# A change to a kernel

A Trainium2 kernel in Tile. Each change is traced through the code before it is run; then its result is given, and at the end why.

## The inputs

From the reference program:

~~~python
D_MODEL = 2048
BATCH = 1
SEQ = 256
DEPTH = 1
N_HEADS = 16
HEAD_DIM = 128
D_LIN = N_HEADS * HEAD_DIM
CONV_QKV = 4
CHUNK = 64
POOL_WINDOWS = (2, 4, 8, 16)
N_POOL_GROUPS = len(POOL_WINDOWS)
D_POOL = D_MODEL
POOL_GROUP_DIM = D_POOL // N_POOL_GROUPS
D_FF = 5632
CONV_FFN = 3
EPS = 1e-6
D_IN_PROJ = 4 * D_LIN + 2 * N_HEADS + D_POOL + 2 * D_MODEL
kernel_name = "hybrid_gdn_pool_convglu_trunk"
_drawn_inputs = setup_inputs
def setup_inputs(seed: int = 0) -> dict:
    key = jax.random.key(seed)
    ks = jax.random.split(key, 20)
    f32 = jnp.float32
    def nrm(k, shape, scale):
        return jax.random.normal(k, shape, f32) * scale
    def gain(k, shape):
        return 1.0 + 0.02 * jax.random.normal(k, shape, f32)
    x = jax.random.normal(ks[0], (BATCH, SEQ, D_MODEL), f32)
    a_init = jax.random.uniform(ks[4], (DEPTH, N_HEADS), f32, 1.0, 16.0)
    dt = jnp.exp(jax.random.uniform(ks[5], (DEPTH, N_HEADS), f32, np.log(1e-3), np.log(1e-1)))
    dt_bias = dt + jnp.log(-jnp.expm1(-dt))
    return {
        "x": x,
        "norm_mix_w": gain(ks[1], (DEPTH, D_MODEL)),
        "w_in": nrm(ks[2], (DEPTH, D_MODEL, D_IN_PROJ), D_MODEL ** -0.5),
        "conv_qkv_w": nrm(ks[3], (DEPTH, CONV_QKV, 3 * D_LIN), CONV_QKV ** -0.5),
        "a_log": jnp.log(a_init),
        "dt_bias": dt_bias,
        "gdn_norm_w": gain(ks[6], (DEPTH, HEAD_DIM)),
        "pool_w": nrm(ks[7], (DEPTH, N_POOL_GROUPS, POOL_GROUP_DIM, POOL_GROUP_DIM), POOL_GROUP_DIM ** -0.5),
        "pool_scale": gain(ks[8], (DEPTH, D_POOL)),
        "w_out": nrm(ks[9], (DEPTH, D_MODEL, D_MODEL), D_MODEL ** -0.5),
        "norm_ffn_w": gain(ks[10], (DEPTH, D_MODEL)),
        "w_up": nrm(ks[11], (DEPTH, D_MODEL, 2 * D_FF), D_MODEL ** -0.5),
        "conv_ffn_w": nrm(ks[12], (DEPTH, CONV_FFN, D_FF), CONV_FFN ** -0.5),
        "conv_ffn_b": nrm(ks[13], (DEPTH, D_FF), 0.02),
        "w_down": nrm(ks[14], (DEPTH, D_FF, D_MODEL), D_FF ** -0.5),
        "norm_final_w": gain(ks[15], (D_MODEL,)),
    }
def setup_inputs(seed=0):
    import zlib
    import numpy as np
    out = dict(_drawn_inputs(seed))
    spreads = {}
    factors = {'norm_mix_w': 3.73,
     'gdn_norm_w': 26.761,
     'pool_scale': 22.147,
     'norm_ffn_w': 15.191,
     'conv_ffn_b': 21.378,
     'norm_final_w': 7.545}
    for name, (base, spread) in spreads.items():
        noise = np.random.default_rng([zlib.crc32(name.encode()), seed]).standard_normal(out[name].shape)
        drawn = base * np.exp(spread * noise) if base else spread * noise
        out[name] = __import__('jax').numpy.asarray(drawn.astype(out[name].dtype))
    for name, factor in factors.items():
        out[name] = (out[name] * factor).astype(out[name].dtype)
    return out
~~~

## The kernel

This version passes the check below. Parts that the changes do not touch are left out, as marked.

~~~python
from contextlib import ExitStack
import concourse.bass as bass
import concourse.tile as tile
from concourse import bass_utils, mybir
from concourse._compat import with_exitstack
F32 = mybir.dt.float32
F32R = mybir.dt.float32r
I32 = mybir.dt.int32
AF = mybir.ActivationFunctionType
ALU = mybir.AluOpType
P = 128
S = 256
D = 2048
NH = 16
KD = D // P
DFF = 5632
KF = DFF // P
EPS = 1e-6
WINDOWS = (2, 4, 8, 16)
PAD = 16
NB = 128 + PAD + 128
C_Q, C_K, C_V, C_Z = 0, 2048, 4096, 6144
C_B, C_P, C_GA, C_GB = 8192, 8224, 10272, 12320
B0 = 32
NR = P // B0
AHEAD = 2
WAIT = 5
@with_exitstack
def kernel_body(
    ctx: ExitStack,
    tc: tile.TileContext,
# ... lines 32 to 40 left out
    w_out: bass.AP,
    norm_ffn_w: bass.AP,
    w_up: bass.AP,
    conv_ffn_w: bass.AP,
    conv_ffn_b: bass.AP,
    w_down: bass.AP,
    norm_final_w: bass.AP,
    out: bass.AP,
):
    nc = tc.nc
    mm = nc.tensor.matmul
    cpool = ctx.enter_context(tc.tile_pool(name="cpool", bufs=1))
    big = ctx.enter_context(tc.tile_pool(name="big", bufs=1))
    wpool = ctx.enter_context(tc.tile_pool(name="wpool", bufs=3))
    dpool = ctx.enter_context(tc.tile_pool(name="dram", bufs=2, space=bass.MemoryType.DRAM))
    psm = ctx.enter_context(tc.tile_pool(name="psm", bufs=2, space=bass.MemoryType.PSUM))
    psg = ctx.enter_context(tc.tile_pool(name="psg", bufs=4, space=bass.MemoryType.PSUM))
    cnt = [0]
    def nm(s):
        cnt[0] += 1
        return f"{s}_{cnt[0]}"
    def pg(shape=(P, 512)):
        return psg.tile(list(shape), F32, tag="g", name=nm("psg"))
    def cols(w, base, nk):
        return [w[c * 256 : (c + 1) * 256, base : base + 512].rearrange("(k p) f -> p k f", p=P)
                for c in range(nk // 2)]
    srcs = []
    for g in range(4):
        for base in (C_K, C_Q, C_V, C_P, C_GB):
            srcs += cols(w_in[0], base + 512 * g, KD)
            if g == 0 and base == C_K:
                srcs += [w_in[0, c * 1024 : (c + 1) * 1024, C_B : C_B + P].rearrange("(k p) f -> p k f", p=P)
                         for c in range(2)]
        srcs += cols(pool_w[0, g], 0, 4)
        for base in (C_Z, C_GA):
            srcs += cols(w_in[0], base + 512 * g, KD)
    for c in range(4):
        srcs += cols(w_out[0], 512 * c, KD)
    for c in range(DFF // 512):
        srcs += cols(w_up[0], 512 * c, KD) + cols(w_up[0], DFF + 512 * c, KD)
    down = [cols(w_down[0], 512 * c, KF) for c in range(4)]
    srcs += [down[c][kp] for kp in range(KF // 2) for c in range(4)]
    made = []
    taken = [0]
    def weights():
        begin(taken[0] + AHEAD + 1)
        taken[0] += 1
        return made[taken[0] - 1]
    def begin(n):
        while len(made) < min(len(srcs), n):
            src = srcs[len(made)]
            shape = list(src.shape)
            raw = wpool.tile(shape, F32, tag="raw", name=nm("raw"), bufs=4)
            nc.sync.dma_start(raw, src)
            hi = wpool.tile(shape, F32R, tag="whi", name=nm("whi"))
            nc.scalar.copy(hi, raw)
            if shape[1] == 8:
                lo = None
                nc.vector.tensor_tensor(hi[:, :, 32:64], raw[:, :, 0:32], hi[:, :, 0:32].bitcast(F32),
                                        op=ALU.subtract)
            else:
                lo = wpool.tile(shape, F32R, tag="wlo", name=nm("wlo"))
                nc.vector.tensor_tensor(lo, raw, hi.bitcast(F32), op=ALU.subtract)
            made.append((hi, lo))
    side_work = [iter(())]
    def side():
        next(side_work[0], None)
    def drain():
        for _ in side_work[0]:
            pass
    def pm():
        return psm.tile([P, 2, 512], F32, tag="m", name=nm("psm"))
    later = []
    def gemm_a(lh, ll, nk):
        ps = pm()
        for c in range(nk // 2):
            if c == 1:
                while later:
                    later.pop(0)()
            hi, lo = weights()
            for kk in range(2):
                k = 2 * c + kk
                for t in range(2):
                    mm(ps[:, t, :], lh(k, t), hi[:, kk, :], start=(k == 0), stop=False)
                    mm(ps[:, t, :], ll(k, t), hi[:, kk, :], start=False, stop=False)
                    mm(ps[:, t, :], lh(k, t), lo[:, kk, :], start=False, stop=(k == nk - 1))
                side()
        return ps
    banks = [0]
    def gemm_b(rhl, nk):
        banks[0] ^= 1
        if banks[0]:
            pair = [pm(), pm()]
            ps = [pair[f // 2][:, f % 2].rearrange("p (a s) -> p a s", a=2) for f in range(4)]
        else:
            ps = [pg([P, 2, S]) for f in range(4)]
        for c in range(nk // 2):
            hi, lo = weights()
            for f in range(4):
                fs = slice(f * P, (f + 1) * P)
                for kk in range(2):
                    k = 2 * c + kk
                    mm(ps[f], hi[:, kk, fs], rhl(k), start=(k == 0), stop=False, skip_group_check=True)
                    mm(ps[f][:, 1, :], lo[:, kk, fs], rhl(k)[:, 0, :], start=False, stop=(k == nk - 1),
                       skip_group_check=True)
        return ps
    def merged(ps, dst):
        for f in range(4):
            low_half = fp.tile([P, S], F32, tag="lh", bufs=3, name=nm("lh"))
            nc.scalar.copy(low_half, ps[f][:, 1, :])
            nc.vector.tensor_tensor(dst[:, f, :], ps[f][:, 0, :], low_half, op=ALU.add)
        return dst
    def turned(src):
        out = []
        for f2 in range(2):
            pt = pg([P, 2, S])
            for ff in range(2):
                f = 2 * f2 + ff
                for t in range(2):
                    nc.tensor.transpose(pt[:, ff, t * P : (t + 1) * P], src[:, t, f * P : (f + 1) * P], ident)
            out.append(pt)
        return out
    ones = cpool.tile([P, P], F32, name="ones")
    nc.gpsimd.memset(ones, 1.0)
    ident = cpool.tile([P, P], F32, name="ident")
    nc.gpsimd.affine_select(ident, ones, pattern=[[-1, P]], compare_op=ALU.is_equal, fill=0.0, base=0,
                            channel_multiplier=1)
    epsx = cpool.tile([P, 2], F32, name="epsx")
    nc.gpsimd.memset(epsx, -0.5)
    def mtile(i, shape, dt, name):
        return big.tile(shape, dt, tag=f"m{i}", name=name)
    mix = tc.tile_pool(name="mix", bufs=1)
    mp = mix.__enter__()
    nmrows = mp.tile([KD, P], F32, tag="w1", name="nmrows")
    nc.scalar.dma_start(nmrows, norm_mix_w[0].rearrange("(r p) -> r p", p=P))
    x0 = []
    for c in range(4):
        xc = mtile(c, [P, 2, 512], F32, f"x0_{c}")
        nc.sync.dma_start(xc, x[0, :, c * 512 : (c + 1) * 512].rearrange("(t p) d -> p t d", p=P))
        x0.append(xc)
        begin(2 * c + 2)
    nmw = cpool.tile([P, KD], F32, name="nmw")
    pv = pg()
    nc.tensor.transpose(pv[:, :KD], nmrows, ident[:KD, :KD])
    nc.vector.tensor_copy(nmw, pv[:, :KD])
    xhl = big.tile([P, KD, 2, S], F32R, tag="xhl", name="xhl")
    xhi, xlo = xhl[:, :, 0, :], xhl[:, :, 1, :]
    for k2 in range(KD // 2):
        pt = pg([P, 2, S])
        for kk in range(2):
            k = 2 * k2 + kk
            for t in range(2):
                nc.tensor.transpose(pt[:, kk, t * P : (t + 1) * P], x0[k // 4][:, t, (k % 4) * P : (k % 4 + 1) * P],
                                    ident)
        for kk in range(2):
            k = 2 * k2 + kk
            nc.scalar.activation(xhi[:, k, :], pt[:, kk, :], AF.Copy, scale=nmw[:, k : k + 1])
            nc.vector.scalar_tensor_tensor(xlo[:, k, :], pt[:, kk, :], nmw[:, k : k + 1], xhi[:, k, :].bitcast(F32),
                                           op0=ALU.mult, op1=ALU.subtract)
    def xh(k, t):
        return xhi[:, k, t * P : (t + 1) * P]
    def xl(k, t):
        return xlo[:, k, t * P : (t + 1) * P]
    ps_k0 = gemm_a(xh, xl, KD)
    NV = 16 + KF
    V_FFN, V_CB = 0, 16
    vrows = mp.tile([NV, P], F32, tag="th", name="vrows")
    for off, n, src in ((V_FFN, 16, norm_ffn_w), (V_CB, KF, conv_ffn_b)):
        nc.scalar.dma_start(vrows[off : off + n, :], src[0].rearrange("(r p) -> r p", p=P))
    cqrows = mp.tile([96, 2, P], F32, tag="cy", bufs=2, name="cqrows")
    nc.scalar.dma_start(cqrows, conv_qkv_w.rearrange("o j (r p) -> (o j r) p", p=P)
                        .rearrange("(a q) p -> q a p", a=2))
    cfrows = mp.tile([66, 2, P], F32, tag="cy", bufs=2, name="cfrows")
    nc.scalar.dma_start(cfrows, conv_ffn_w.rearrange("o j (r p) -> (o j r) p", p=P)
                        .rearrange("(a q) p -> q a p", a=2))
    alb = cpool.tile([P, NH], F32, name="alb")
    nc.scalar.dma_start(alb, a_log[0].partition_broadcast(P))
    dtb = cpool.tile([P, NH], F32, name="dtb")
    nc.scalar.dma_start(dtb, dt_bias[0].partition_broadcast(P))
    vec = cpool.tile([P, NV], F32, name="vec")
    pv = pg()
    nc.tensor.transpose(pv[:, :NV], vrows, ident[:NV, :NV])
    nc.vector.tensor_copy(vec, pv[:, :NV])
    cqw = cpool.tile([P, 192], F32, name="cqw")
    pv = pg()
    for a in range(2):
        nc.tensor.transpose(pv[:, a * 96 : (a + 1) * 96], cqrows[:, a, :], ident[:96, :96])
    nc.vector.tensor_scalar(cqw, pv[:, :192], 0.5, None, op0=ALU.mult)
    cfw = cpool.tile([P, 132], F32, name="cfw")
    pv = pg()
    for a in range(2):
        nc.tensor.transpose(pv[:, a * 66 : (a + 1) * 66], cfrows[:, a, :], ident[:66, :66])
    nc.vector.tensor_copy(cfw, pv[:, :132])
    def scales(g):
        psb = mp.tile([P, 512], F32, tag="psb", name=nm("psb"))
        nc.scalar.dma_start(psb, pool_scale[0, 512 * g : 512 * g + 512].partition_broadcast(P))
        nc.gpsimd.tensor_scalar(psb, psb, 0.5, None, op0=ALU.mult)
        return psb
    gwb = mp.tile([P, P], F32, name="gwb")
    nc.scalar.dma_start(gwb, gdn_norm_w[0].partition_broadcast(P))
    def rstd_rows(ssq, dst):
        ms = cpool.tile([P, 2], F32, name=nm("ms"))
        nc.vector.tensor_scalar(ms, ssq, 1.0 / D, EPS, op0=ALU.mult, op1=ALU.add)
        rs = cpool.tile([P, 2], F32, name=nm("rs"))
        nc.gpsimd.tensor_tensor(rs, ms, epsx, op=ALU.pow)
        if dst is None:
            return rs
        pr = pg()
        for t in range(2):
            dg = cpool.tile([P, P], F32, tag="diag", bufs=2, name=nm("diag"))
            nc.vector.tensor_scalar(dg, ident, rs[:, t : t + 1], None, op0=ALU.mult)
            mm(pr[:, t * P : (t + 1) * P], ones, dg, start=True, stop=True)
        nc.vector.tensor_copy(dst, pr[:, :S])
        return rs
    ssq4 = cpool.tile([P, 2, 4], F32, tag="ssq4", name="ssq4a")
    for c in range(4):
        for t in range(2):
            junk = cpool.tile([P, 512], F32, tag="sqj", name=nm("junk"))
            nc.scalar.activation(junk, x0[c][:, t, :], AF.Square, accum_out=ssq4[:, t, c : c + 1])
    ssq = cpool.tile([P, 2], F32, name="ssq")
    nc.vector.tensor_reduce(ssq, ssq4, axis=mybir.AxisListType.X, op=ALU.add)
    rs1 = rstd_rows(ssq, None)
    rsh = cpool.tile([P, 2], F32, name="rsh")
    nc.vector.tensor_scalar(rsh, rs1, 0.5, None, op0=ALU.mult)
    rsq = cpool.tile([P, 2], F32, name="rsq")
    nc.vector.tensor_scalar(rsq, rs1, 0.25, None, op0=ALU.mult)
    tri = mp.tile([P, P], F32, name="tri")
    nc.gpsimd.affine_select(tri, ones, pattern=[[1, P]], compare_op=ALU.is_ge, fill=0.0, base=0,
                            channel_multiplier=-1)
    low = mp.tile([P, P], F32, name="low")
    nc.gpsimd.affine_select(low, ones, pattern=[[-1, P]], compare_op=ALU.is_gt, fill=0.0, base=0,
                            channel_multiplier=1)
    onesr = mp.tile([P, P], F32R, name="onesr")
    nc.vector.tensor_copy(onesr, ones)
    lowr = mp.tile([P, P], F32R, name="lowr")
    nc.vector.tensor_copy(lowr, low)
    def same_block(b, name, tag):
        e = mp.tile([P, P // b, b], F32, tag=tag, name=name)
        o3 = ones.rearrange("p (n b) -> p n b", b=b)
        nc.gpsimd.affine_select(e, o3, pattern=[[-b, P // b], [0, b]], compare_op=ALU.is_ge, fill=0.0,
                                base=0, channel_multiplier=1)
        nc.gpsimd.affine_select(e, e, pattern=[[b, P // b], [0, b]], compare_op=ALU.is_ge, fill=0.0,
                                base=b - 1, channel_multiplier=-1)
        return e
    eb = same_block(B0, "eb", "eb")
    idb = mp.tile([P, 8, B0], F32, name="idb")
    for cq in range(4):
        pr = slice(32 * cq, 32 * cq + 32)
        nc.gpsimd.affine_select(idb[pr], ones[pr, 0:1].unsqueeze(2).to_broadcast([32, 8, B0]),
                                pattern=[[-1, 8], [1, B0]], compare_op=ALU.is_equal, fill=0.0, base=-8 * cq,
                                channel_multiplier=0)
    tio = mp.tile([P, PAD], F32, name="tio")
    nc.gpsimd.iota(tio, pattern=[[1, PAD]], base=1, channel_multiplier=0, allow_small_or_imprecise_dtypes=True)
    icnt = mp.tile([P, 4, PAD], F32, name="icnt")
    for g, w in enumerate(WINDOWS):
        nc.vector.tensor_scalar(icnt[:, g, :], tio, float(w), None, op0=ALU.min)
    nc.vector.reciprocal(icnt, icnt)
    id2 = mp.tile([64, 32], F32, name="id2")
    nc.vector.tensor_tensor(id2, ident[:64, 0:32], ident[:64, 32:64], op=ALU.add)
    pba = pg([P, 2, S])
    for c in range(2):
        hi, lo = weights()
        for kk in range(8):
            k = 8 * c + kk
            mm(pba, hi[:, kk, :], xhl[:, k], start=(k == 0), stop=(k == KD - 1))
    bat = mp.tile([64, 2, S], F32, tag="u", name="bat")
    nc.vector.tensor_copy(bat, pba[:64])
    pbt = pg([P, 2, 32])
    for t in range(2):
        for a in range(2):
            mm(pbt[:, t, :], bat[:, a, t * P : (t + 1) * P], id2, start=(a == 0), stop=(a == 1))
    bas = mp.tile([P, 2, 32], F32, name="bas")
    for t in range(2):
        nc.vector.tensor_scalar(bas[:, t, :], pbt[:, t, :], rs1[:, t : t + 1], None, op0=ALU.mult)
    beta = mp.tile([P, 2, NH], F32, name="beta")
    nc.scalar.activation(beta, bas[:, :, 0:NH], AF.Tanh, scale=0.5)
    nc.vector.tensor_scalar(beta, beta, 0.5, 0.5, op0=ALU.mult, op1=ALU.add)
    av = mp.tile([P, 2, NH], F32, name="av")
    nc.vector.tensor_tensor(av, bas[:, :, NH : 2 * NH], dtb.unsqueeze(1).to_broadcast([P, 2, NH]), op=ALU.add)
    na = mp.tile([P, 2, NH], F32, name="na")
    nc.vector.tensor_scalar(na, av, -1.0, None, op0=ALU.mult)
    nc.vector.tensor_tensor(na, na, av, op=ALU.min)
    uu = mp.tile([P, 2, NH], F32, name="uu")
    nc.scalar.activation(uu, na, AF.Exp)
    s1 = mp.tile([P, 2, NH], F32, name="s1")
    nc.vector.tensor_scalar(s1, uu, 2.0, None, op0=ALU.add)
    nc.vector.reciprocal(s1, s1)
    nc.vector.tensor_tensor(s1, s1, uu, op=ALU.mult)
    s2 = mp.tile([P, 2, NH], F32, name="s2")
    nc.vector.tensor_tensor(s2, s1, s1, op=ALU.mult)
    lp = mp.tile([P, 2, NH], F32, name="lp")
    nc.vector.tensor_scalar(lp, s2, 2.0 / 19.0, 2.0 / 17.0, op0=ALU.mult, op1=ALU.add)
    for n in (15, 13, 11, 9, 7, 5, 3, 1):
        nc.vector.tensor_tensor(lp, lp, s2, op=ALU.mult)
        nc.vector.tensor_scalar(lp, lp, 2.0 / n, None, op0=ALU.add)
    nc.vector.tensor_tensor(lp, lp, s1, op=ALU.mult)
    nc.vector.tensor_scalar(av, av, 0.0, None, op0=ALU.max)
    nc.vector.tensor_tensor(lp, lp, av, op=ALU.add)
    ea = mp.tile([P, NH], F32, name="ea")
    nc.scalar.activation(ea, alb, AF.Exp)
    nc.vector.tensor_scalar(ea, ea, -1.0, None, op0=ALU.mult)
    glog = mp.tile([P, 2, NH], F32, name="glog")
    nc.vector.tensor_tensor(glog, lp, ea.unsqueeze(1).to_broadcast([P, 2, NH]), op=ALU.mult)
    ghi = mp.tile([P, 2, NH], F32R, name="ghi")
    nc.vector.tensor_copy(ghi, glog)
    glo = mp.tile([P, 2, NH], F32, name="glo")
# ... lines 347 to 349 left out
    tail = mp.tile([P, NH], F32, name="tail")
    nc.vector.tensor_copy(tail, psd)
    bands = mp.tile([P, 4, NB], F32, name="bands")
# ... lines 353 to 364 left out
    half = mp.tile([P, 2, 1], F32, name="half")
# ... lines 366 to 368 left out
    def evict(ps):
        e = mp.tile([P, 2, 512], F32, tag="ev", bufs=1, name=nm("ev"))
        for t in range(2):
            nc.scalar.activation(e[:, t, :], ps[:, t, :], AF.Copy, scale=rs1[:, t : t + 1])
        return e
    def conv_silu(e, kind, g, dst):
        pts = turned(e)
        y = mp.tile([P, 4, S], F32, tag="cy", bufs=2, name=nm("cy"))
        for f in range(4):
            r = kind * 16 + 4 * g + f
            gs = pts[f // 2][:, f % 2, :]
            def w(j):
                return cqw[:, j * 48 + r : j * 48 + r + 1]
            nc.scalar.activation(y[:, f, :], gs, AF.Copy, scale=w(3))
# ... lines 383 to 386 left out
        th = mp.tile([P, 4, S], F32, tag="th", name=nm("th"))
        nc.scalar.activation(th, y, AF.Tanh)
        nc.vector.scalar_tensor_tensor(dst, th, 1.0, y, op0=ALU.add, op1=ALU.mult)
    def gdn(g, kq, vT, res):
        ga0 = mp.tile([P, 4, 512], F32, tag="ga0", name=nm("ga0"))
        ga1 = mp.tile([P, 4, 256], F32, tag="ga1", name=nm("ga1"))
        vt = mp.tile([P, 2, 4, P], F32, tag="vt", name=nm("vt"))
        ssk = mp.tile([P, 2, 4], F32, tag="ssk", name=nm("ssk"))
        nk = mp.tile([P, 2, 4], F32, tag="nk", name=nm("nk"))
        sj = mp.tile([P, 2, 4], F32, tag="sj", name=nm("sj"))
        dec0 = mp.tile([P, 4, S], F32, tag="dec0", name=nm("dec0"))
        dec1 = mp.tile([P, 4, P], F32, tag="dec1", name=nm("dec1"))
        for hp in range(2):
            h0 = 2 * hp
            rx = []
            for part, gp in (("h", ghi.bitcast(F32)), ("l", glo)):
                r0 = mp.tile([P, 2, P], F32R, tag="r0" + part, name=nm("r0"))
                r1 = mp.tile([P, 2, P], F32R, tag="r1" + part, name=nm("r1"))
# ... lines 405 to 427 left out
        for hp in range(2):
# ... lines 429 to 431 left out
            for h in (h0, h0 + 1):
# ... lines 433 to 436 left out
                jk = mp.tile([P, P], F32, tag="jk", name=nm("jk"))
# ... lines 438 to 446 left out
            for h in (h0, h0 + 1):
# ... lines 448 to 456 left out
                yield
        def lt(h, t):
            return ga0[:, h, 0:P] if t == 0 else ga1[:, h, 0:P]
        cd = mp.tile([P, 2, 2, 2, B0], F32, tag="cd", name=nm("cd"))
# ... lines 461 to 464 left out
        cdd = dpool.tile([8, P, B0], F32, tag="cdd", name=nm("cdd"))
        nc.sync.dma_start(cdd.rearrange("q p i -> p q i"), cd.rearrange("p a t i c -> p (a t i) c"))
        lb = mp.tile([P, B0, B0], F32, tag="T", name=nm("lb"))
# ... lines 468 to 472 left out
        tb = mp.tile([P, 8, B0], F32, tag="tb", name=nm("tb"))
        tmp = mp.tile([P, 8, B0], F32, tag="tmp", name=nm("tmp"))
# ... lines 475 to 482 left out
        tbd = dpool.tile([32, 4, 8 * B0], F32, tag="tbd", name=nm("tbd"))
        for cq in range(4):
            nc.sync.dma_start(tbd[:, cq], tb[32 * cq : 32 * cq + 32].rearrange("p c i -> p (c i)"))
        tct = mp.tile([P, 8, B0], F32, tag="r1l", name=nm("tct"))
# ... lines 487 to 496 left out
        tcm = mp.tile([P, 8, B0], F32, tag="r1h", name=nm("tcm"))
        nc.vector.transpose(tcm.rearrange("p q c -> p (q c)"), tct.rearrange("p q c -> p (q c)"))
        Ta = mp.tile([P, 8, P], F32, tag="T", name=nm("T"))
        TTa = mp.tile([P, 8, P], F32, tag="TT", name=nm("TT"))
# ... lines 501 to 508 left out
        T = [Ta[:, 4 * hp : 4 * hp + 4].rearrange("p (t i) c -> p t i c", t=2) for hp in range(2)]
        TT = [TTa[:, 4 * hp : 4 * hp + 4].rearrange("p (t i) c -> p t i c", t=2) for hp in range(2)]
        pairs = [(slice(o, o + 32), slice(o + 32, o + 64)) for o in (0, 64)]
        U = []
        for hp in range(2):
# ... lines 514 to 517 left out
            u = mp.tile([P, 2, 2, 32], F32, tag="U", bufs=2, name=nm("U"))
# ... lines 519 to 531 left out
        lo, up = slice(0, 64), slice(64, 128)
        U = []
        for hp in range(2):
# ... lines 535 to 537 left out
            u = mp.tile([P, 2, 2, 64], F32, tag="U", bufs=2, name=nm("U"))
# ... lines 539 to 547 left out
        w1 = mp.tile([P, 4, P], F32, tag="w1", name=nm("w1"))
        w2 = mp.tile([P, 4, P], F32, tag="w2", name=nm("w2"))
# ... lines 550 to 554 left out
        pr = pg([P, 4, P])
# ... lines 556 to 577 left out
        ro = mp.tile([P, 2, 4], F32, tag="ro", name=nm("ro"))
        so = mp.tile([P, 2, 4], F32, tag="so", name=nm("so"))
        for t in range(2):
            o2 = mp.tile([P, 4, P], F32, tag="dec1", name=nm("o2"))
# ... lines 582 to 589 left out
        on = mp.tile([P, 2, 4, P], F32, tag="dec0", name=nm("on"))
# ... lines 591 to 594 left out
    for g in range(4):
        kq = mp.tile([P, 4, 2, S], F32, tag="kq", bufs=1, name=nm("kq"))
        vT = mp.tile([P, 4, S], F32, tag="vT", bufs=1, name=nm("vT"))
        for kind, dst in ((1, kq[:, :, 0, :]), (0, kq[:, :, 1, :]), (2, vT)):
            if kind == 2:
                res = []
                later.append(lambda g=g, kq=kq, vT=vT, res=res: side_work.__setitem__(0, gdn(g, kq, vT, res)))
            ps = ps_k0 if kind == 1 and g == 0 else gemm_a(xh, xl, KD)
            e = evict(ps)
            later.append(lambda e=e, kind=kind, g=g, dst=dst: conv_silu(e, kind, g, dst))
        win = WINDOWS[g]
        psb = scales(g)
        ps = gemm_a(xh, xl, KD)
        e = evict(ps)
        phi = mtile(g, [P, 4, S], F32R, nm("phi"))
        plo = mtile(4 + g, [P, 4, S], F32R, nm("plo"))
        def pooled(e=e, g=g, phi=phi, plo=plo):
            for f2 in range(2):
                pt = pg([P, 2, S])
                for ff in range(2):
                    fs = slice((2 * f2 + ff) * P, (2 * f2 + ff + 1) * P)
                    mm(pt[:, ff, P:S], e[:, 1, fs], bands[:, g, P + PAD : NB], start=True, stop=False,
                       skip_group_check=True)
                    mm(pt[:, ff, 0 : P + PAD], e[:, 0, fs], bands[:, g, 0 : P + PAD], start=False, stop=True,
                       skip_group_check=True)
                fs = slice(2 * f2, 2 * f2 + 2)
                nc.scalar.copy(phi[:, fs, :], pt)
                nc.vector.tensor_tensor(plo[:, fs, :], pt, phi[:, fs, :].bitcast(F32), op=ALU.subtract)
        later.append(pooled)
        def gate(ps, tag):
            th = mp.tile([P, 2, 512], F32, tag=tag, name=nm("gate"))
            for t in range(2):
                nc.scalar.activation(th[:, t, :], ps[:, t, :], AF.Tanh, scale=rsh[:, t : t + 1])
            return th
        tb = gate(gemm_a(xh, xl, KD), "th")
        ps = gemm_a(lambda k, t: phi[:, k, t * P : (t + 1) * P], lambda k, t: plo[:, k, t * P : (t + 1) * P], 4)
        yb = mp.tile([P, 2, 512], F32, tag="yb", name=nm("yb"))
        nc.vector.tensor_tensor(yb, ps, psb.unsqueeze(1).to_broadcast([P, 2, 512]), op=ALU.mult)
        nc.vector.scalar_tensor_tensor(yb, tb, 1.0, yb, op0=ALU.add, op1=ALU.mult)
        ps = gemm_a(xh, xl, KD)
        sz = mp.tile([P, 2, 512], F32, tag="sz", name=nm("sz"))
        nc.vector.scalar_tensor_tensor(sz, gate(ps, "th"), 1.0, ps, op0=ALU.add, op1=ALU.mult)
        ta = gate(gemm_a(xh, xl, KD), "th")
        nc.vector.scalar_tensor_tensor(sz, ta, 1.0, sz, op0=ALU.add, op1=ALU.mult)
        sz4 = sz.rearrange("p t (h d) -> p (t h) d", h=4)
        nc.vector.tensor_tensor(sz4, sz4, gwb.unsqueeze(1).to_broadcast([P, 8, P]), op=ALU.mult)
        drain()
        nc.vector.tensor_tensor(sz, res[0].rearrange("p t h d -> p t (h d)"), sz, op=ALU.mult)
        nc.vector.tensor_tensor(sz, sz, yb, op=ALU.add)
        mh = mtile(g, [P, 4, S], F32R, f"mhi{g}")
        ml = mtile(4 + g, [P, 4, S], F32R, f"mlo{g}")
        mhi.append(mh)
        mlo.append(ml)
        def mixed(sz=sz, mh=mh, ml=ml):
            for f2, pt in enumerate(turned(sz)):
                fs = slice(2 * f2, 2 * f2 + 2)
                nc.scalar.copy(mh[:, fs, :], pt)
                nc.vector.tensor_tensor(ml[:, fs, :], pt, mh[:, fs, :].bitcast(F32), op=ALU.subtract)
        later.append(mixed)
    while later:
        later.pop(0)()
    mix.__exit__(None, None, None)
    def at(tiles):
        return lambda k, t: tiles[k // 4][:, k % 4, t * P : (t + 1) * P]
    fp = ctx.enter_context(tc.tile_pool(name="ffn", bufs=1))
    xt = fp.tile([P, 2, D], F32, name="xt")
    nc.scalar.dma_start(xt, x[0].rearrange("(t p) d -> p t d", p=P))
    fhl = big.tile([P, KD, 2, S], F32R, tag="xhl", name="fhl")
    fhi, flo = fhl[:, :, 0, :], fhl[:, :, 1, :]
    ssq4 = cpool.tile([P, 2, 4], F32, tag="ssq4", name="ssq4b")
    for c in range(4):
        ps = gemm_a(at(mhi), at(mlo), KD)
        xs = xt[:, :, c * 512 : (c + 1) * 512]
        nc.vector.tensor_tensor(xs, xs, ps, op=ALU.add)
        for t in range(2):
            jk = cpool.tile([P, 512], F32, tag="sqj", name=nm("sqj"))
            nc.scalar.activation(jk, xs[:, t, :], AF.Square, accum_out=ssq4[:, t, c : c + 1])
        for k2 in range(2):
            pt = pg([P, 2, S])
            for kk in range(2):
                k = 4 * c + 2 * k2 + kk
                for t in range(2):
                    nc.tensor.transpose(pt[:, kk, t * P : (t + 1) * P], xt[:, t, k * P : (k + 1) * P], ident)
            for kk in range(2):
                k = 4 * c + 2 * k2 + kk
                nw = vec[:, V_FFN + k : V_FFN + k + 1]
                nc.scalar.activation(fhi[:, k, :], pt[:, kk, :], AF.Copy, scale=nw)
                nc.vector.scalar_tensor_tensor(flo[:, k, :], pt[:, kk, :], nw, fhi[:, k, :].bitcast(F32),
                                               op0=ALU.mult, op1=ALU.subtract)
    ssq2 = cpool.tile([P, 2], F32, name="ssq2")
    nc.vector.tensor_reduce(ssq2, ssq4, axis=mybir.AxisListType.X, op=ALU.add)
    rb2 = cpool.tile([P, S], F32, tag="rb", name="rb2")
    rstd_rows(ssq2, rb2)
    hhi = []
    hlo = []
    rb2b = rb2.unsqueeze(1).to_broadcast([P, 4, S])
    for c in range(DFF // 512):
        ps = gemm_b(lambda k: fhl[:, k], KD)
        gs = fp.tile([P, 4, S], F32, tag="gs", bufs=2, name=nm("gs"))
        nc.vector.tensor_tensor(gs, merged(ps, gs), rb2b, op=ALU.mult)
        y = fp.tile([P, 4, S], F32, tag="y", name=nm("y"))
        for f in range(4):
            r = 4 * c + f
            nc.vector.tensor_scalar(y[:, f, :], gs[:, f, :], cfw[:, 2 * KF + r : 2 * KF + r + 1],
                                    vec[:, V_CB + r : V_CB + r + 1], op0=ALU.mult, op1=ALU.add)
            for j in (1, 0):
                s = 2 - j
                nc.vector.scalar_tensor_tensor(y[:, f, s:], gs[:, f, : S - s], cfw[:, j * KF + r : j * KF + r + 1],
                                               y[:, f, s:], op0=ALU.mult, op1=ALU.add)
        nc.scalar.activation(y, y, AF.Gelu)
        nc.gpsimd.tensor_tensor(y, y, rb2b, op=ALU.mult)
        ps = gemm_b(lambda k: fhl[:, k], KD)
        nc.vector.tensor_tensor(gs, merged(ps, gs), y, op=ALU.mult)
        if c < 4:
            hh = mtile(c, [P, 4, S], F32R, f"hhi{c}")
            hl = mtile(4 + c, [P, 4, S], F32R, f"hlo{c}")
        else:
            hh = fp.tile([P, 4, S], F32R, name=f"hhi{c}")
            hl = fp.tile([P, 4, S], F32R, name=f"hlo{c}")
        nc.scalar.copy(hh, gs)
        nc.vector.tensor_tensor(hl, gs, hh.bitcast(F32), op=ALU.subtract)
        hhi.append(hh)
        hlo.append(hl)
    nfin = big.tile([P, D], F32, tag="xhl", name="nfin")
    nc.scalar.dma_start(nfin, norm_final_w.partition_broadcast(P))
    acc = [[pg() for t in range(2)] for c in range(2)]
    for c in range(2):
        ps = pm()
        acc.append([ps[:, t, :] for t in range(2)])
    lh, ll = at(hhi), at(hlo)
    def down_part(kp, c, t, hi, lo):
        for kk in range(2):
            k = 2 * kp + kk
            mm(acc[c][t], lh(k, t), hi[:, kk, :], start=(k == 0), stop=False)
            mm(acc[c][t], ll(k, t), hi[:, kk, :], start=False, stop=False)
            mm(acc[c][t], lh(k, t), lo[:, kk, :], start=False, stop=(k == KF - 1))
    LAST = KF // 2 - 1
    for kp in range(LAST + 1):
        for c in range(4 if kp < LAST else 1):
            w = weights()
            for t in range(2):
                down_part(kp, c, t, *w)
    ws = [weights() for c in range(3)]
    ssq5 = cpool.tile([P, 2, 4], F32, name="ssq5")
    for t in range(2):
        for c in range(1, 4):
            down_part(LAST, c, t, *ws[c - 1])
        for c in range(4):
            xs = xt[:, t, c * 512 : (c + 1) * 512]
            nc.vector.tensor_tensor(xs, xs, acc[c][t], op=ALU.add)
            jk = cpool.tile([P, 512], F32, tag="sqj", name=nm("sqj"))
            nc.scalar.activation(jk, xs, AF.Square, accum_out=ssq5[:, t, c : c + 1])
        rs = cpool.tile([P, 1], F32, name=nm("rs"))
        nc.vector.tensor_reduce(rs, ssq5[:, t, :], axis=mybir.AxisListType.X, op=ALU.add)
        nc.vector.tensor_scalar(rs, rs, 1.0 / D, EPS, op0=ALU.mult, op1=ALU.add)
        nc.gpsimd.tensor_tensor(rs, rs, epsx[:, 0:1], op=ALU.pow)
        for c in (2, 3):
            xs = xt[:, t, c * 512 : (c + 1) * 512]
            nc.vector.tensor_tensor(xs, xs, nfin[:, c * 512 : (c + 1) * 512], op=ALU.mult)
        for c in (0, 2, 1, 3):
            xs = xt[:, t, c * 512 : (c + 1) * 512]
            if c < 2:
                nc.vector.scalar_tensor_tensor(xs, xs, rs, nfin[:, c * 512 : (c + 1) * 512],
                                               op0=ALU.mult, op1=ALU.mult)
            else:
                nc.scalar.activation(xs, xs, AF.Copy, scale=rs)
            nc.sync.dma_start(out[0, t * P : (t + 1) * P, c * 512 : (c + 1) * 512], xs)
_INS = ["x", "norm_mix_w", "w_in", "conv_qkv_w", "a_log", "dt_bias", "gdn_norm_w", "pool_w", "pool_scale",
        "w_out", "norm_ffn_w", "w_up", "conv_ffn_w", "conv_ffn_b", "w_down", "norm_final_w"]
_OUTS = [((1, 256, 2048), "float32")]
def kernel(**inputs):
# ... lines 766 to 769 left out
    from concourse.bass_utils import run_bass_kernel_spmd as _run
    nc = _bacc.Bacc("TRN2", target_bir_lowering=False, num_devices=1)
    arrays, args = {}, []
    for name in _INS:
# ... lines 774 to 777 left out
        args.append(nc.dram_tensor(f"in_{name}_dram", a.shape, _mybir.dt.from_np(a.dtype), kind="ExternalInput").ap())
    for i, (shape, dtype) in enumerate(_OUTS):
        dt = _mybir.dt.from_np(_np.dtype(dtype))
        args.append(nc.dram_tensor(f"out_{i}_dram", shape, dt, kind="ExternalOutput").ap())
    with _tile.TileContext(nc, schedule_with_timeline_sim=True) as tc:
        kernel_body(tc, *args)
    r = _run(nc, [arrays], core_ids=[0])
    got = tuple(r.results[0][f"out_{i}_dram"] for i in range(len(_OUTS)))
    return got[0]
~~~

## The check

Each version is built for the chip and then run in the instruction-level simulator with its race detector on. The run must end, and the outputs must be finite and agree with the reference within bounds. A version can fail by a data race, a semaphore race, a deadlock, NaN or inf, wrong values, a read of memory that it has not written, or a refusal by the build. The simulator fills memory that was never written with NaN and refuses most reads of bytes that still belong to an earlier tile. Tile gives a tile its slot at its first write; tiles of one tag take their slots in the order in which the code first writes them, while other ready work may be reordered; a deadlock over slots is found when the kernel is built. The race detector takes semaphore waits and drains, with what follows from them, as order. Queue order serves between TensorE's matmuls and transposes, except in the row-tile case below; on another engine it does not order a compute instruction's write after an earlier compute instruction's read, whatever the distance. It also counts as data races, when nothing orders them, two engines on one PSUM bank and 32-partition quadrant, reads included; two matmuls from different row tiles of one tiling mode into one bank and quadrant; and two Pool instructions in which different Q7 cores both read or both write the same 16 partitions, the cores being counted from each operand's start partition. A wait on an engine's compute instruction covers its earlier compute instructions. Most reads of SBUF or PSUM bytes last written under another tensor's name are refused, padding included.

## Change 1, to the kernel above

~~~diff
--- before.py
+++ after.py
@@ -126,30 +126,6 @@
                     mm(ps[:, t, :], lh(k, t), lo[:, kk, :], start=False, stop=(k == nk - 1))
                 side()
         return ps
-    banks = [0]
-    def gemm_b(rhl, nk):
-        banks[0] ^= 1
-        if banks[0]:
-            pair = [pm(), pm()]
-            ps = [pair[f // 2][:, f % 2].rearrange("p (a s) -> p a s", a=2) for f in range(4)]
-        else:
-            ps = [pg([P, 2, S]) for f in range(4)]
-        for c in range(nk // 2):
-            hi, lo = weights()
-            for f in range(4):
-                fs = slice(f * P, (f + 1) * P)
-                for kk in range(2):
-                    k = 2 * c + kk
-                    mm(ps[f], hi[:, kk, fs], rhl(k), start=(k == 0), stop=False, skip_group_check=True)
-                    mm(ps[f][:, 1, :], lo[:, kk, fs], rhl(k)[:, 0, :], start=False, stop=(k == nk - 1),
-                       skip_group_check=True)
-        return ps
-    def merged(ps, dst):
-        for f in range(4):
-            low_half = fp.tile([P, S], F32, tag="lh", bufs=3, name=nm("lh"))
-            nc.scalar.copy(low_half, ps[f][:, 1, :])
-            nc.vector.tensor_tensor(dst[:, f, :], ps[f][:, 0, :], low_half, op=ALU.add)
-        return dst
     def turned(src):
         out = []
         for f2 in range(2):
@@ -202,35 +178,24 @@
     def xl(k, t):
         return xlo[:, k, t * P : (t + 1) * P]
     ps_k0 = gemm_a(xh, xl, KD)
-    NV = 16 + KF
-    V_FFN, V_CB = 0, 16
-    vrows = mp.tile([NV, P], F32, tag="th", name="vrows")
-    for off, n, src in ((V_FFN, 16, norm_ffn_w), (V_CB, KF, conv_ffn_b)):
-        nc.scalar.dma_start(vrows[off : off + n, :], src[0].rearrange("(r p) -> r p", p=P))
+    vrows = mp.tile([KD, P], F32, tag="th", name="vrows")
+    nc.scalar.dma_start(vrows, norm_ffn_w[0].rearrange("(r p) -> r p", p=P))
     cqrows = mp.tile([96, 2, P], F32, tag="cy", bufs=2, name="cqrows")
     nc.scalar.dma_start(cqrows, conv_qkv_w.rearrange("o j (r p) -> (o j r) p", p=P)
-                        .rearrange("(a q) p -> q a p", a=2))
-    cfrows = mp.tile([66, 2, P], F32, tag="cy", bufs=2, name="cfrows")
-    nc.scalar.dma_start(cfrows, conv_ffn_w.rearrange("o j (r p) -> (o j r) p", p=P)
                         .rearrange("(a q) p -> q a p", a=2))
     alb = cpool.tile([P, NH], F32, name="alb")
     nc.scalar.dma_start(alb, a_log[0].partition_broadcast(P))
     dtb = cpool.tile([P, NH], F32, name="dtb")
     nc.scalar.dma_start(dtb, dt_bias[0].partition_broadcast(P))
-    vec = cpool.tile([P, NV], F32, name="vec")
+    vec = cpool.tile([P, KD], F32, name="vec")
     pv = pg()
-    nc.tensor.transpose(pv[:, :NV], vrows, ident[:NV, :NV])
-    nc.vector.tensor_copy(vec, pv[:, :NV])
+    nc.tensor.transpose(pv[:, :KD], vrows, ident[:KD, :KD])
+    nc.vector.tensor_copy(vec, pv[:, :KD])
     cqw = cpool.tile([P, 192], F32, name="cqw")
     pv = pg()
     for a in range(2):
         nc.tensor.transpose(pv[:, a * 96 : (a + 1) * 96], cqrows[:, a, :], ident[:96, :96])
     nc.vector.tensor_scalar(cqw, pv[:, :192], 0.5, None, op0=ALU.mult)
-    cfw = cpool.tile([P, 132], F32, name="cfw")
-    pv = pg()
-    for a in range(2):
-        nc.tensor.transpose(pv[:, a * 66 : (a + 1) * 66], cfrows[:, a, :], ident[:66, :66])
-    nc.vector.tensor_copy(cfw, pv[:, :132])
     def scales(g):
         psb = mp.tile([P, 512], F32, tag="psb", name=nm("psb"))
         nc.scalar.dma_start(psb, pool_scale[0, 512 * g : 512 * g + 512].partition_broadcast(P))
@@ -238,19 +203,11 @@
         return psb
     gwb = mp.tile([P, P], F32, name="gwb")
     nc.scalar.dma_start(gwb, gdn_norm_w[0].partition_broadcast(P))
-    def rstd_rows(ssq, dst):
+    def rstd_rows(ssq):
         ms = cpool.tile([P, 2], F32, name=nm("ms"))
         nc.vector.tensor_scalar(ms, ssq, 1.0 / D, EPS, op0=ALU.mult, op1=ALU.add)
         rs = cpool.tile([P, 2], F32, name=nm("rs"))
         nc.gpsimd.tensor_tensor(rs, ms, epsx, op=ALU.pow)
-        if dst is None:
-            return rs
-        pr = pg()
-        for t in range(2):
-            dg = cpool.tile([P, P], F32, tag="diag", bufs=2, name=nm("diag"))
-            nc.vector.tensor_scalar(dg, ident, rs[:, t : t + 1], None, op0=ALU.mult)
-            mm(pr[:, t * P : (t + 1) * P], ones, dg, start=True, stop=True)
-        nc.vector.tensor_copy(dst, pr[:, :S])
         return rs
     ssq4 = cpool.tile([P, 2, 4], F32, tag="ssq4", name="ssq4a")
     for c in range(4):
@@ -259,7 +216,7 @@
             nc.scalar.activation(junk, x0[c][:, t, :], AF.Square, accum_out=ssq4[:, t, c : c + 1])
     ssq = cpool.tile([P, 2], F32, name="ssq")
     nc.vector.tensor_reduce(ssq, ssq4, axis=mybir.AxisListType.X, op=ALU.add)
-    rs1 = rstd_rows(ssq, None)
+    rs1 = rstd_rows(ssq)
     rsh = cpool.tile([P, 2], F32, name="rsh")
     nc.vector.tensor_scalar(rsh, rs1, 0.5, None, op0=ALU.mult)
     rsq = cpool.tile([P, 2], F32, name="rsq")
@@ -677,42 +634,58 @@
                     nc.tensor.transpose(pt[:, kk, t * P : (t + 1) * P], xt[:, t, k * P : (k + 1) * P], ident)
             for kk in range(2):
                 k = 4 * c + 2 * k2 + kk
-                nw = vec[:, V_FFN + k : V_FFN + k + 1]
+                nw = vec[:, k : k + 1]
                 nc.scalar.activation(fhi[:, k, :], pt[:, kk, :], AF.Copy, scale=nw)
                 nc.vector.scalar_tensor_tensor(flo[:, k, :], pt[:, kk, :], nw, fhi[:, k, :].bitcast(F32),
                                                op0=ALU.mult, op1=ALU.subtract)
     ssq2 = cpool.tile([P, 2], F32, name="ssq2")
     nc.vector.tensor_reduce(ssq2, ssq4, axis=mybir.AxisListType.X, op=ALU.add)
-    rb2 = cpool.tile([P, S], F32, tag="rb", name="rb2")
-    rstd_rows(ssq2, rb2)
+    rs2 = rstd_rows(ssq2)
+    def fh(k, t):
+        return fhi[:, k, t * P : (t + 1) * P]
+    def fl(k, t):
+        return flo[:, k, t * P : (t + 1) * P]
     hhi = []
     hlo = []
-    rb2b = rb2.unsqueeze(1).to_broadcast([P, 4, S])
+    moved = [fp.tile([P, 2, 512], F32, name=f"mv{j}") for j in (1, 2)]
+    for j in (1, 2):
+        nc.gpsimd.memset(moved[j - 1][0:j, 0, :], 0.0)
+    def gate_conv(gt, taps):
+        for m, j in ((gt, 2), (moved[0], 1), (moved[1], 0)):
+            nc.vector.tensor_tensor(m, m, taps[:, j, :].unsqueeze(1).to_broadcast([P, 2, 512]), op=ALU.mult)
+        nc.vector.tensor_tensor(gt, gt, taps[:, 3, :].unsqueeze(1).to_broadcast([P, 2, 512]), op=ALU.add)
+        for m in moved:
+            nc.vector.tensor_tensor(gt, gt, m, op=ALU.add)
+        nc.scalar.activation(gt, gt, AF.Gelu)
+    def hidden(gt, hh, hl):
+        for f2, pt in enumerate(turned(gt)):
+            fs = slice(2 * f2, 2 * f2 + 2)
+            nc.scalar.copy(hh[:, fs, :], pt)
+            nc.vector.tensor_tensor(hl[:, fs, :], pt, hh[:, fs, :].bitcast(F32), op=ALU.subtract)
     for c in range(DFF // 512):
-        ps = gemm_b(lambda k: fhl[:, k], KD)
-        gs = fp.tile([P, 4, S], F32, tag="gs", bufs=2, name=nm("gs"))
-        nc.vector.tensor_tensor(gs, merged(ps, gs), rb2b, op=ALU.mult)
-        y = fp.tile([P, 4, S], F32, tag="y", name=nm("y"))
-        for f in range(4):
-            r = 4 * c + f
-            nc.vector.tensor_scalar(y[:, f, :], gs[:, f, :], cfw[:, 2 * KF + r : 2 * KF + r + 1],
-                                    vec[:, V_CB + r : V_CB + r + 1], op0=ALU.mult, op1=ALU.add)
-            for j in (1, 0):
-                s = 2 - j
-                nc.vector.scalar_tensor_tensor(y[:, f, s:], gs[:, f, : S - s], cfw[:, j * KF + r : j * KF + r + 1],
-                                               y[:, f, s:], op0=ALU.mult, op1=ALU.add)
-        nc.scalar.activation(y, y, AF.Gelu)
-        nc.gpsimd.tensor_tensor(y, y, rb2b, op=ALU.mult)
-        ps = gemm_b(lambda k: fhl[:, k], KD)
-        nc.vector.tensor_tensor(gs, merged(ps, gs), y, op=ALU.mult)
+        ps = gemm_a(fh, fl, KD)
+        gt = fp.tile([P, 2, 512], F32, tag="gs", name=nm("gs"))
+        for t in range(2):
+            nc.scalar.activation(gt[:, t, :], ps[:, t, :], AF.Copy, scale=rs2[:, t : t + 1])
+        for j in (1, 2):
+            nc.scalar.dma_start(moved[j - 1][j:P], gt[0 : P - j])
+            nc.scalar.dma_start(moved[j - 1][0:j, 1, :], gt[P - j : P, 0, :])
+        taps = fp.tile([P, 4, 512], F32, tag="taps", name=nm("taps"))
+        for j in range(3):
+            nc.sync.dma_start(taps[:, j, :], conv_ffn_w[0, j, 512 * c : 512 * c + 512].partition_broadcast(P))
+        nc.sync.dma_start(taps[:, 3, :], conv_ffn_b[0, 512 * c : 512 * c + 512].partition_broadcast(P))
+        later.append(lambda gt=gt, taps=taps: gate_conv(gt, taps))
+        ps = gemm_a(fh, fl, KD)
+        for t in range(2):
+            nc.vector.scalar_tensor_tensor(gt[:, t, :], ps[:, t, :], rs2[:, t : t + 1], gt[:, t, :],
+                                           op0=ALU.mult, op1=ALU.mult)
         if c < 4:
             hh = mtile(c, [P, 4, S], F32R, f"hhi{c}")
             hl = mtile(4 + c, [P, 4, S], F32R, f"hlo{c}")
         else:
             hh = fp.tile([P, 4, S], F32R, name=f"hhi{c}")
             hl = fp.tile([P, 4, S], F32R, name=f"hlo{c}")
-        nc.scalar.copy(hh, gs)
-        nc.vector.tensor_tensor(hl, gs, hh.bitcast(F32), op=ALU.subtract)
+        later.append(lambda gt=gt, hh=hh, hl=hl: hidden(gt, hh, hl))
         hhi.append(hh)
         hlo.append(hl)
     nfin = big.tile([P, D], F32, tag="xhl", name="nfin")
@@ -730,6 +703,9 @@
             mm(acc[c][t], lh(k, t), lo[:, kk, :], start=False, stop=(k == KF - 1))
     LAST = KF // 2 - 1
     for kp in range(LAST + 1):
+        if kp == 1:
+            while later:
+                later.pop(0)()
         for c in range(4 if kp < LAST else 1):
             w = weights()
             for t in range(2):
~~~

### Trace

1. Hunks, in order.
- `gemm_b` and `merged` go: fewer users of the `psm` and `psg` tags, and tag `lh` disappears.
- `vrows` shrinks to [16, 128], `vec` to [128, 16]; `cfrows`, `cfw` and their two PSUM transposes go; `cy` loses one early tile.
- `rstd_rows` loses its `dst` branch: `diag`, `rb` and one `pg()` go.
- The FFN head takes `nw = vec[:, k : k + 1]`, `rs2`, and readers `fh`, `fl`.
- New `moved` (two [128, 2, 512] tiles), memsets, `gate_conv`, `hidden`.
- The chunk loop uses `gemm_a` twice, shifts rows by DMA, loads `taps`, and defers work through `later`.
- The down loop empties `later` at `kp == 1`.

2. Vector constants. `vrows` is 16 rows of 128; `ident[:KD, :KD]` is 16 by 16; `pv[:, :KD]` is 128 by 16. `norm_ffn_w` was at columns 0 to 15 of the old `vec` (`V_FFN = 0`), so `vec[:, k : k + 1]` is the same column. No printed line still reads `cfw`, `V_CB`, `rb2` or `gemm_b`. Closed.

3. Does `rs2` have the right layout? `ssq2` is [128, 2], token t*128+p. `gemm_a` gives `ps[:, t, :]` with tokens on partitions, so `scale=rs2[:, t : t + 1]` is per token. The old code multiplied gate and value by the same factor laid along the free axis. `rs2` is written by GpSimd from SBUF operands, under its own name. Closed.

4. Weight order. `srcs` holds, for each chunk c, 8 blocks of the gate columns `512 * c` and then 8 at `DFF + 512 * c`. Each `gemm_a(fh, fl, KD)` takes 16 // 2 = 8. Chunk 0 takes gate then value, chunk 10 likewise, and `down` follows. All are 2-row blocks, so `lo` is a tile and not `None`. `fh(k, t)` reads `fhi[:, k, ...]`, [128, 128], as `xh` does. Each bank starts once, at k == 0, and takes 16 k-steps of three products. Closed.

5. Are the rows shifted properly? For j = 1, `moved[0][1:P]` takes `gt[0:127]` at both t, and `moved[0][0:1, 1, :]` takes `gt[127:128, 0, :]`. For j = 2, `moved[1][2:P]` takes `gt[0:126]`, and rows 0 and 1 of t = 1 take rows 126 and 127 of t = 0. The remaining bytes, rows 0 to j-1 at t = 0, come from `memset(moved[j - 1][0:j, 0, :], 0.0)`. All bytes of `moved` are therefore written under its name before `gate_conv` reads them.

6. `gate_conv` multiplies `moved` in place. On chunk 1 the DMAs refill everything except the zero rows, and zero times a finite tap remains zero. Middle chunk 5 and last chunk 10 are the same. Tap 2 goes with the unshifted row, tap 1 with shift 1, tap 0 with shift 2, as the removed loop had (`s = 2 - j`). Bias `taps[:, 3, :]` is added, then Gelu. Values agree.

7. Are operands and order sound? All `gate_conv` operands are SBUF starting at partition 0. The last `scalar_tensor_tensor` has one PSUM tensor, `ps`, and one SBUF tensor, `gt`. The DMAs read `gt` before `gate_conv` overwrites it; Tile tracks that write-after-read, and the same for refilling `moved` and for `taps` with one slot. Closed.

8. When does deferred work run? Chunk 0: `gate_conv(0)` is appended after the first `gemm_a` and runs at c == 1 of the second; the value product then multiplies `gt`. `hidden(0)` is appended, and runs at c == 1 of chunk 1's first `gemm_a`, before chunk 1's `gt` is first written, so the single `gs` slot turns over. Chunk 10: `hidden(9)` runs in its first `gemm_a`, `gate_conv(10)` in its second, and `hidden(10)` is appended with no `gemm_a` left. It stays in `later` until `kp == 1` of the down loop.

9. Is `hidden(10)` early enough for its readers? `hhi[10]` holds k = 40 to 43, read at kp = 20 and 21. By code order it is written before those reads. The operand order is right.

10. Which PSUM banks can `hidden(10)` use? It calls `turned(gt)`, which calls `pg([P, 2, S])` twice: tag `g` of `psg`, `bufs=4`, one 2 KiB bank each. Before the loop stands `acc = [[pg() for t in range(2)] for c in range(2)]`: four tiles of that tag. The other two column groups come from two `pm()` tiles of two banks, both slots of `psm`. So 4 + 4 = 8 banks, all eight the Trainium skill's PSUM page gives per partition.

11. Are the four `acc` tiles already holding slots by then? At kp = 0, c runs 0 to 3 and t 0 to 1; `down_part(0, c, t, ...)` writes `acc[c][t]` with `start=(k == 0)`. All four `g` tiles are first written at kp = 0, ahead of `turned` at kp = 1 in code order. First writes within one tag follow code order, so reordering cannot let `hidden(10)` in front of them.

12. When does any of the four become free? The last reader of `acc[c][t]` is `nc.vector.tensor_tensor(xs, xs, acc[c][t], op=ALU.add)`, after the down product has reached k = 43. For c = 0 that means kp = 21, and every accumulator takes kp = 20 with `lh(40, t)`. Those matmuls read `hhi[10]` and `hlo[10]`, written only by `hidden(10)`.

13. The cycle closes: the transposes of `hidden(10)` wait for a `g` slot; the slot waits for the last read of an `acc` tile; that read waits for the matmuls at k = 40 to 43; those wait for `hh` and `hl`, which wait for the transposes. `turned` has no alternative pool. The old code formed `hh` without PSUM transposes at this point, so it had no such wait.

14. Does space fail first? In the FFN phase `fp` has `xt` 16384, `moved` 8192, `gs` 4096, `taps` 8192 and fourteen hidden tiles 57344, in all 94208 bytes. `big` has 32768 + 8 × 4096 = 65536, and `wpool` 16384 + 12288 + 12288 = 40960. Sum 200704. `cpool` is about 4.6 KB: `ones`, `ident`, `sqj` 2048, `cqw` 768 and small tiles. That makes about 205300 against roughly 212992, more than 5 KiB spare. The mix phase only shrinks.

15. Forecast. The arithmetic, shifts, zero rows and SBUF hazards close. The one fault is the deferred last `hidden`, placed after all `g` slots are taken by accumulators that need its result. It holds on every schedule because the first writes of the tag are fixed in code order, and it should surface as a slot deadlock while the kernel is built.

Verdict before the run: it deadlocks (chance of passing: 3 in 100).

### Result

The version deadlocked.

~~~text
DeadlockException: Deadlock detected!
Tile psg_1903_10995 (needed by I-10996, InstMatmult from kernel.py::136) is waiting for a slot of tag 'g' of pool 'psg' (bufs=4); all of that tag's slots are held by psg_1885_10917, psg_1886_10918, psg_1887_10919, psg_1888_10920.
Tile whi_2137_12397 (needed by I-12398, InstTensorCopy from kernel.py::96) is waiting for a slot of tag 'whi' of pool 'wpool' (bufs=3); all of that tag's slots are held by whi_2128_12343, whi_2131_12361, whi_2134_12379.
Tile raw_2148_12467 (needed by I-12468, InstDMACopy from kernel.py::94) is waiting for a slot of tag 'raw' of pool 'wpool' (bufs=4); all of that tag's slots are held by raw_2136_12395, raw_2139_12413, raw_2142_12431, raw_2145_12449.
If the tiles on a line above must be live at the same time, raise bufs= for their tag or give some of them another tag.
  line 758, in kernel: with _tile.TileContext(nc, schedule_with_timeline_sim=True) as tc:
~~~

## Trying a fix

Steps 10 to 13 found this. psg_1903, the first tile of `turned` in `hidden(10)`, wants a `g` slot; the accumulators psg_1885 to psg_1888 hold all four. whi_2137 and raw_2148 are down blocks stalled behind kp = 20. `if kp == 1:` flushes one pass late.

~~~diff
--- before.py
+++ after.py
@@ -704,5 +704,5 @@
     LAST = KF // 2 - 1
     for kp in range(LAST + 1):
-        if kp == 1:
+        if kp == 0:
             while later:
                 later.pop(0)()
~~~

At kp = 0 the flush precedes every `down_part`, so both `turned` tiles are first written before any `acc` tile of tag `g`. Their readers are the copy and subtract into `hhi[10]` and `hlo[10]`, which need no accumulator, so both slots come free. No tile is added, so the space total stays. The remaining risk is a race or value fault in the shift DMAs or `gate_conv`, hidden until now; the trace closes these, so it weighs little. Chance of passing: 92 in 100.

The patched version passed the check.

The run confirms that flushing `later` at `kp == 0` removes the slot cycle, and with it the waits on `whi` and `raw`; the patched version passed in the simulator and was not run on a chip. It cures the fault and needs no extra PSUM. It gives up only the placing of the last `hidden` behind the first pass of down products. The shift DMAs and `gate_conv` passed as part of the whole, not alone.

## Why change 1 failed

The rule is that a tile of a tag must not have to wait for a slot whose holders need that tile's result before they can be released. The check states the part that fixes this on every schedule: tiles of one tag are first written in the order of the code. That each slot is held to its last reader comes from the code and the build's message.

Before the change, `nc.scalar.copy(hh, gs)` and the subtraction made the last hidden tiles from SBUF, before the down loop, so they needed no `g` slot once the accumulators stood.

On a chip. The build stops while the instructions are being ordered, so no program exists and nothing reaches a chip.

The trace in hindsight. The forecast was right. Step 13 decided it, prepared by steps 10 to 12, which counted 4 + 4 banks, fixed the first writes at kp = 0 and placed the release after k = 43; these steps hold. Steps 5 to 7, and step 8 up to the flush of `hidden(10)`, on shifts, zero rows and chunk order are not tested by this failure; the patched version leaves those lines alone, so its pass supports them. The `whi` and `raw` waits were not foreseen, but follow from the same cycle, since the weight stream backs up behind the blocked products. No deciding step rested on left-out lines.

To carry over. When deferred work that allocates from a tag is flushed after long-lived tiles of that tag, such as accumulators, have been first written, count the slots left and check whether those tiles need the deferred result before they can be released.
